# A change to a kernel

A Trainium2 kernel in raw Bass. Each change is traced through the code before it is run; then its result is given, and at the end why.

## The inputs

From the reference program:

~~~python
D_MODEL = 1024
BATCH = 1
SEQ = 256
DEPTH = 2
CHUNK = 64
HEAD_DIM = 64
N_SELF_HEADS = 12
N_DIFF_HEADS = 6
N_MEM_HEADS = 4
N_MEM = 256
SELF_WIDTH = N_SELF_HEADS * HEAD_DIM
MEM_WIDTH = N_MEM_HEADS * HEAD_DIM
IN_WIDTH = 3 * SELF_WIDTH + MEM_WIDTH
LEFT_CHUNKS = 8
BAND = (LEFT_CHUNKS + 1) * CHUNK
REL_CLIP = 128
N_REL = 2 * REL_CLIP + 1
Q_BLOCK = 128
D_FF = 2816
ROPE_THETA = 10000.0
EPS = 1e-6
NEG_INF = -1e30
N_MIXERS = 2
N_A_LAYERS = (DEPTH + 1) // 2
N_B_LAYERS = DEPTH // 2
DEPTH_2 = 1
N_MIXERS_2 = 3
N_LAYERS_A = len(range(0, DEPTH_2, N_MIXERS_2))
N_LAYERS_B = len(range(1, DEPTH_2, N_MIXERS_2))
N_LAYERS_C = len(range(2, DEPTH_2, N_MIXERS_2))
DEEPNORM_ALPHA = (2.0 * DEPTH_2) ** 0.25
DEEPNORM_BETA = (8.0 * DEPTH_2) ** -0.25
LN_EPS = 1e-5
A_HEADS = 8
A_HEAD_DIM = D_MODEL // A_HEADS
MOBA_BLOCK = 256
MOBA_TOPK = 3
MOBA_Q_CHUNK = 16
REL_BUCKETS = 32
REL_MAX_DIST = 128
B_GROUPS = 8
B_WIDTH = 2 * D_MODEL
B_CHUNK = 128
C_HEADS = 4
C_CHUNK = 64
def setup_inputs(seed=0):
    out = dict(first_inputs(seed))
    for name, value in second_inputs(seed + 1).items():
        if name != "x":
            out[name + "_2"] = value
    return out
def setup_inputs(seed=0):
    import zlib
    import numpy as np
    out = dict(_drawn_inputs(seed))
    spreads = {}
    factors = {'mem_norm': 6.696,
     'mem_q_norm': 8.0,
     'mem_k_norm': 8.0,
     'a_q_norm': 4.641,
     'a_k_norm': 6.18,
     'b_q_norm': 2.953,
     'b_k_norm': 2.827,
     'b_lambda_k1': 2.8,
     'b_lambda_k2': 2.752,
     'b_subln': 3.146,
     'moe_b_router_2': 2.833,
     'moe_b_gate_up_2': 8.0,
     'moe_b_down_2': 8.0}
    for name, (base, spread) in spreads.items():
        noise = np.random.default_rng([zlib.crc32(name.encode()), seed]).standard_normal(out[name].shape)
        drawn = base * np.exp(spread * noise) if base else spread * noise
        out[name] = __import__('jax').numpy.asarray(drawn.astype(out[name].dtype))
    for name, factor in factors.items():
        out[name] = (out[name] * factor).astype(out[name].dtype)
    return out
~~~

## The kernel

This version passes the check below. Parts that the changes do not touch are left out, as marked.

~~~python
from contextlib import ExitStack
import math
import numpy as np
import concourse.bass as bass
from concourse import mybir
F32 = mybir.dt.float32
F32R = mybir.dt.float32r
BF16 = mybir.dt.bfloat16
I32 = mybir.dt.int32
ALU = mybir.AluOpType
ACT = mybir.ActivationFunctionType
AX = mybir.AxisListType
P = 128
# ... lines 14 to 17 left out
HD = 64
# ... lines 19 to 38 left out
RAW = 6
# ... lines 40 to 55 left out
RING = 8
# ... lines 57 to 60 left out
def n_diff(groups, n):
    return sum(g["diff"] for g in groups[:n + 1])
def build(nc, a, out):
    with ExitStack() as ctx:
        sem = lambda name: ctx.enter_context(nc.semaphore(name))
        def sb(name, shape, dt=F32, stack=ctx):
            return stack.enter_context(nc.sbuf_tensor("sb_" + name, shape, dt))
# ... lines 68 to 75 left out
        nat, more_raw = nat_more[:, 0, :].rearrange("p (b d) -> p b d", b=TB), nat_more[:, 1, :]
# ... lines 77 to 89 left out
        ang = sb("ang", [P, 5, TB * 32])
# ... lines 91 to 122 left out
        sums = sb("sums", [P, TB, 32], stack=att)
# ... lines 124 to 137 left out
        iota_row, before, ones = masks[:, 0:P], masks[:, P:2 * P], masks[:, 2 * P:3 * P]
# ... lines 139 to 159 left out
            raw[:, 0:2, :], raw[:, 2:4, :], late_raw[:], nat_more[:], raw[:, 4:6, :], w_free[:, 0:2, :], w_free[:, 2:4, :],
            w_free[:, 4:6, :])]
        ln1 = slots[4][:, 0:CH].rearrange("p (a d) -> p a d", a=2)
        moe.close()
        turned_rows.close()
        halves = (slice(0, SLOTS), slice(SLOTS, P))
        ps = ctx.enter_context(nc.psum_tensor("ps", [P, 8, 512], F32))
        qk_flat = qkT[:].rearrange("p a b -> p (a b)")
        rel_rows = probT[:].rearrange("p a b c -> p (a b c)")
        strip = more_raw.rearrange("p (h w) -> p h w", h=8)
        mem = prob[:].rearrange("p a b c -> p (a b c)").rearrange("p (b d) -> p b d", b=TB)
        ext = nc.dram_tensor("ext", (3, 12, 512), F32)
        raw_loaded = [sem(f"raw_loaded{i}") for i in range(RAW)]
        hi_made, lo_made, chunk_used = sem("hi_made"), sem("lo_made"), sem("chunk_used")
        x_loaded, ident_loaded, rows_loaded = sem("x_loaded"), sem("ident_loaded"), sem("rows_loaded")
        small_loaded = sem("small_loaded")
        up_limited = sem("up_limited")
        flip_loaded = sem("flip_loaded")
        bias_loaded, bias_step, bias_made = sem("bias_loaded"), sem("bias_step"), sem("bias_made")
        gcol_turned, qscale_made = sem("gcol_turned"), sem("qscale_made")
        squared, std_made, rstd_made, normed = sem("squared"), sem("std_made"), sem("rstd_made"), sem("normed")
        eps_made, down_half, out_half, out_added = (
            sem("eps_made"), sem("down_half"), sem("out_half"), sem("out_added"))
        turned, turn_hi, turn_lo = sem("turned"), sem("turn_hi"), sem("turn_lo")
        sig_made, gated_made, act_made = sem("sig_made"), sem("gated_made"), sem("act_made")
        act_hi, act_lo = sem("act_hi"), sem("act_lo")
        x_updated = sem("x_updated")
        mem_loaded, proj_read = sem("mem_loaded"), sem("proj_read")
        rel_loaded, ext_turned, ext_rows, ext_made, ext_copied, ext_stored, strip_loaded, strip_ready = (
            sem("rel_loaded"), sem("ext_turned"), sem("ext_rows"), sem("ext_made"), sem("ext_copied"),
            sem("ext_stored"), sem("strip_loaded"), sem("strip_ready"))
        mask_made = sem("mask_made")
        head_step, head_ms, head_std, heads_ready = (sem("head_step"), sem("head_ms"), sem("head_std"),
                                                     sem("heads_ready"))
        qk_turned, tiles_copied, q_copied, k_copied = (sem("qk_turned"), sem("tiles_copied"), sem("q_copied"),
                                                       sem("k_copied"))
        scored, max_made, prob_made, total_read, mixed, probT_turned, probT_made, pv_done, o_made = (
# ... lines 197 to 202 stand in the diff
        moe_loaded, wr_cut, wr_ready, logits_done, logits_copied, logits_folded = (
            sem("moe_loaded"), sem("wr_cut"), sem("wr_ready"), sem("logits_done"), sem("logits_copied"),
            sem("logits_folded"))
        route_step, chosen_made, shifted, route_exp, crowd_done, crowd_made = (
            sem("route_step"), sem("chosen_made"), sem("shifted"), sem("route_exp"), sem("crowd_done"),
            sem("crowd_made"))
        xn_hi_made, xn_lo_made = sem("xn_hi_made"), sem("xn_lo_made")
        scale_made, residual_added = sem("scale_made"), sem("residual_added")
        picked, gathered = sem("picked"), sem("gathered")
        m_sig_made, m_g_made, m_gu_made, m_act_made = (sem("m_sig_made"), sem("m_g_made"), sem("m_gu_made"),
                                                       sem("m_act_made"))
        gate_read, up_read = sem("gate_read"), sem("up_read")
        folded, pickT_turned, pickT_made = sem("folded"), sem("pickT_turned"), sem("pickT_made")
        gates_made, quad_gates_made, gates_turned, gates_copied, down_bias_loaded, down_bias_added = (
            sem("gates_made"), sem("quad_gates_made"), sem("gates_turned"), sem("gates_copied"), sem("down_bias_loaded"),
            sem("down_bias_added"))
        y_hi_made, y_lo_made, last_scattered, ln1_loaded = (
            sem("y_hi_made"), sem("y_lo_made"), sem("last_scattered"), sem("ln1_loaded"))
        out_stored = sem("out_stored")
        sel_made, xs_made = sem("sel_made"), sem("xs_made")
        slot_loaded = [sem(f"slot_loaded{k}") for k in range(RING)]
        block = ctx.enter_context(nc.Block())
        c_ffn1 = lambda i: i * LAYER_C
        c_kv = lambda i: i * LAYER_C + FFN_C
        c_in = lambda i: c_kv(i) + KV_C
        c_out = lambda i: c_in(i) + IN_C
        c_ffn2 = lambda i: c_out(i) + OUT_C
        c_moba = 2 * LAYER_C
        c_moba_out = c_moba + MOBA_IN_C
        round_laps = lambda r: (ROUND_C // RING) * r
        step_t = lambda s: 4 + EXPERT_C * s
        used_no = lambda t, laps: MOE_C0 + t + 1 + RING * laps
        loaded_no = lambda t, laps: 16 * (t // RING + 1) + 16 * laps
        g_kv, g_in, g_out = (lambda i: 8 * i), (lambda i: 8 * i + 1), (lambda i: 8 * i + 6)
        g_moba, g_moba_out = 16, 22
        u_layer, u_moba = (lambda i: 8 * i), 16
        T_FFN1, T_MEM, T_MIX, T_O, T_FFN2 = range(5)
# ... lines 240 to 243 left out
        def attention_groups(kind):
            groups = []
            if kind != "moba":
                groups = [dict(b=b, nk=TB, qk=[(12 + h // 2, 14 + h // 2, h % 2) for h in range(4)], bias=None,
                               dv=HD, v=("kvm", 256), o=SELF_W, n=4, diff=False) for b in range(TB)]
            order = [(b, h0) for b in (1, 0) for h0 in (0, 4, 8)]
            if kind == "rel":
                order = [(b, h0) for b in (1, 0) for h0 in (0, 4)] + [(b, 8) for b in (1, 0)]
            if kind == "moba":
                for b in (1, 0):
                    for h0 in (0, 4):
                        groups.append(dict(b=b, nk=b + 1, qk=[(h, 8 + h, None) for h in range(h0, h0 + 4)],
                                           bias=(h0, 4), dv=P, v=("pr", 2 * D + h0 * P), o=h0 * P, n=4, diff=False))
            else:
                for b, h0 in order:
                    qk = [(h // 2, 6 + h // 2, h % 2) for h in range(h0, h0 + 4)]
                    if kind == "rel":
                        groups.append(dict(b=b, nk=b + 1, qk=qk, bias=(h0, 4), dv=HD, v=("pr", 2 * SELF_W + h0 * HD),
                                           o=h0 * HD, n=4, diff=False))
                    else:
                        groups.append(dict(b=b, nk=b + 1, qk=qk, bias=(0, 1), dv=2 * HD, v=("pr", 2 * SELF_W + h0 * HD),
                                           o=h0 * HD, n=2, diff=True))
            return groups
# ... lines 267 to 275 left out
        def row_by_distance(heads):
            return rel_rows[0:heads, 512:1024]
        @block.sync
        def _(sp):
            def load_chunk(c, src, laps=0, shape=None):
                if c >= RAW or not isinstance(laps, int):
                    sp.wait_ge(lo_made, LAP * laps + (c - RAW + 1))
                dst = raw[:, c % RAW, :].rearrange("p (a n) -> p a n", a=shape)
                sp.dma_start(dst, src).then_inc(raw_loaded[c % RAW], 16)
# ... lines 285 to 308 left out
            def store_rows(n, heads):
                sp.wait_ge(ext_copied, n + 1)
                sp.dma_start(ext[n, 0:heads, :], row_by_distance(heads)).then_inc(ext_stored, 16)
                sp.wait_ge(ext_stored, 16 * (n + 1))
            def load_strips(n, dst, h0, heads):
                for h in range(heads):
                    src = bass.AP(ext, (n * 12 + h0 + h) * 512, [[1, P], [1, REL_W]])
                    sp.dma_start(dst[:, h, :], src).then_inc(strip_loaded, 16)
# ... lines 317 to 337 left out
            for i in range(2):
# ... lines 339 to 350 left out
                if i == 0:
                    sp.wait_ge(chunk_used, c_out(0))
                    load_strips(0, strip_b, 8, 4)
                    sp.wait_ge(o_made, u_layer(1))
                    sp.dma_start(mem, tok(a["mem"][0])).then_inc(mem_loaded, 16)
                ffn_chunks(c_ffn2(i), a["ffn2_w_gate"][i], a["ffn2_w_up"][i], a["ffn2_w_down"][i])
            sp.wait_ge(o_made, u_moba)
# ... lines 358 to 364 left out
            def expert_chunk(part, e, j, t, laps=0):
# ... lines 366 to 372 left out
                dst = slots[t % RING].rearrange("p (a n) -> p a n", a=4 if part == "down" else 2)
                sp.dma_start(dst, src).then_inc(slot_loaded[t % RING], 16)
# ... lines 375 to 384 left out
            sp.wait_ge(o_made, u_moba + 4)
# ... lines 386 to 431 left out
        def _(pool):
# ... lines 433 to 435 left out
            for t in range(2):
                src = qk_flat[0:96, t * D:(t + 1) * D]
                part = qk_flat[0:96, 3 * D:3 * D + 512].bitcast(BF16)
                if t == 1:
                    pool.tensor_scalar(src, src, 1.0, None, ALU.add).then_inc(bias_step, 1)
# ... lines 441 to 471 left out
            pool.tensor_scalar(grow[:], ident[:], ALPHA, None, ALU.mult).then_inc(scale_made, 1)
        @block.scalar
        def _(sc):
# ... lines 475 to 481 left out
            def norm(n, t, src, ready=None):
                warm(ACT.Sqrt)
                if t:
                    sc.wait_ge(turned, 4 * t)
                for b in range(TB):
                    if ready:
                        sc.wait_ge(*ready[b])
                    sc.activation(nat[:, b, :], src[:, b, :], ACT.Square,
                                  accum_out=stat[:, b:b + 1]).then_inc(squared, 1)
                    sc.wait_ge(squared, TB * n + b + 1)
                    sc.activation(stat[:, 4 + b:5 + b], stat[:, b:b + 1], ACT.Sqrt, bias=stat[:, 14:15],
# ... lines 493 to 525 left out
            def project(g0, c0, order, dst, during=None, heads_of=None, before_second=None, before_read=None):
                for n, col in enumerate(order):
# ... lines 528 to 531 left out
                        cut(c + AHEAD)
                    if n and heads_of is not None:
                        head_roots(heads_of, n)
                    if late:
                        cut(c + AHEAD)
                    if before_second:
                        before_second(n)
                    if ahead:
                        cut(c + 1 + AHEAD)
                    if during:
                        during()
                    if before_read:
                        before_read(n)
                    if dst is None:
                        continue
                    sc.wait_ge(chunk_used, c + 2)
                    bank = 4 + 2 * (g % 2)
                    ins = sc.activation(dst[:, :, 512 * col:512 * (col + 1)], ps[:, bank:bank + 2, :], ACT.Copy)
                    if heads_of is not None and 1 <= n <= 3:
                        sq = head_squares(heads_of).rearrange("p (b w) -> p b w", b=TB)
                        ins = sc.activation(sq, ps[:, bank:bank + 2, :], ACT.Square)
                    ins.then_inc(proj_read, 1)
            def tile_copies(w, kind, tiles, pairs_before):
                for m, tile in enumerate(tiles):
                    t = tile % 8
                    sc.wait_ge(qk_turned, 8 * w + pairs_before + m // 2 + 1)
                    src = ps[:, t // 2, (t % 2) * S:(t % 2 + 1) * S]
                    if is_key(kind, tile):
                        ins = sc.activation(qkT[:, tile, :], src, ACT.Copy)
                    elif tile >= 12:
                        ins = sc.activation(qkT[:, tile, :], src, ACT.Identity, scale=qscale[:, w:w + 1])
                    elif kind == "rel":
                        ins = sc.activation(qkT[:, tile, :], src, ACT.Identity, scale=qscale[:, 2:3])
                    else:
                        ins = sc.activation(qkT[:, tile, :], src, ACT.Copy, scale=HD ** -0.5)
                    ins.then_inc(tiles_copied, 1)
            def moba_keys():
                for t in range(8):
                    sc.wait_ge(qk_turned, 8 * 2 + 4 + t // 2 + 1)
                    sc.activation(qkT[:, 8 + t, :], ps[:, t // 2, (t % 2) * S:(t % 2 + 1) * S],
                                  ACT.Copy).then_inc(k_copied, 1)
            def attend(u0, groups, later_tiles=None, ending=None):
                def exps(n):
                    g, u, p = groups[n], u0 + n, (u0 + n) % 2
                    sc.wait_ge(max_made, u + 1)
                    for h in range(4):
                        src = ps[:, 2 * p + h % 2, (h // 2) * S:(h // 2) * S + g["nk"] * P]
# ... lines 579 to 584 stand in the diff
                def remainder():
                    sc.wait_ge(ext_stored, 16)
                    if u0 == 0:
                        sc.wait_ge(heads_ready, 4)
                    for n in range(len(groups)):
                        g, u = groups[n], u0 + n
                        sc.wait_ge(probT_turned, u + 1)
                        if u:
                            sc.wait_ge(pv_done, u)
                        m = g["n"] * g["nk"] * P
                        sc.activation(probT[:].rearrange("p a b c -> p (a b c)")[:, 0:m],
                                      ps[:, 4:6, :].rearrange("p a b -> p (a b)")[:, 0:m],
                                      ACT.Copy).then_inc(probT_made, 1)
                        if n == 0 and later_tiles:
                            later_tiles()
                        if n + 2 < len(groups):
# ... lines 601 to 606 stand in the diff
                sc.wait_ge(ln_var, n + 1)
                sc.activation(stat[:, 4:6], stat[:, 2:4], ACT.Sqrt).then_inc(ln_std, 1)
            def head_roots(i, n):
                s0 = head_sums(n)
                sc.wait_ge(head_ms, 4 * i + n)
                sc.activation(sums[:, :, s0:s0 + 8], sums[:, :, s0:s0 + 8], ACT.Sqrt).then_inc(head_std, 1)
            def angles():
                sc.wait_ge(lam_step, 4)
                sc.activation(lam[:, 2:4], lam[:, 0:2], ACT.Exp).then_inc(lam_exp, 1)
                sc.wait_ge(trig_step, TRIG_STEPS)
                sc.activation(trig[:, :, 0, :], ang[:, 3, :].rearrange("p (b f) -> p b f", b=TB), ACT.Sin).then_inc(trig_sin, 1)
                sc.activation(trig[:, :, 1, :], ang[:, 2, :].rearrange("p (b f) -> p b f", b=TB), ACT.Sin).then_inc(trig_sin, 1)
            def memory_norm(i):
                sc.wait_ge(mem_loaded, 16 * (i + 1))
                norm(n_of(i, T_MEM), t_of(i, T_MEM), mem)
            sc.wait_ge(eps_made, 1)
            for i in range(2):
                kind = ("rel", "diff")[i]
                rows = lambda n: [(x_updated, n + b) for b in range(TB)]
                norm(n_of(i, T_FFN1), t_of(i, T_FFN1), x, rows(3) if i else [(x_loaded, 16)] * TB)
                if i == 0:
                    cut(0)
                    sc.wait_ge(qscale_made, 1)
                turn(t_of(i, T_FFN1), gain0[T_FFN1] + 8 * i)
                if i == 0:
                    cut(1)
                ffn_phase(2 * i, c_ffn1(i), lambda: memory_norm(i), lambda: turn(t_of(i, T_MEM), gain0[T_MEM] + 8 * i))
                norm(n_of(i, T_MIX), t_of(i, T_MIX), x, rows(4 * i + 1))
                cut(c_in(i))
                cut(c_in(i) + 1)
                turn(t_of(i, T_MIX), gain0[T_MIX] + 8 * i, 2, range(2))
                sc.wait_ge(chunk_used, c_kv(i) + 2)
                sc.activation(kvm[:], ps[:, 0:2, :], ACT.Copy).then_inc(proj_read, 1)
                turn(t_of(i, T_MIX), gain0[T_MIX] + 8 * i, 2, range(2, 4))
                def later_tiles():
                    tile_copies(i, kind, range(8, 12), 6)
                def sub_root(b):
                    sc.wait_ge(sub_ms, 2 - b)
                    sc.activation(sums[:, b, 0:6], sums[:, b, 0:6], ACT.Sqrt).then_inc(sub_std, 1)
                def first_root():
                    warm(ACT.Sqrt)
                opening, remainder = attend(u_layer(i), attention_groups(kind), later_tiles, first_root if i == 1 else None)
                def between(n):
                    if n == 2:
                        tile_copies(i, kind, range(12, 16), 0)
                    elif n == 3:
                        opening()
                    elif n == 4:
                        tile_copies(i, kind, range(8), 2)
                project(g_in(i), c_in(i), IN_ORDER, pr_view("rel"), heads_of=i, before_read=between)
                remainder()
                if i == 1:
                    sub_root(1)
                    sub_root(0)
                turn(t_of(i, T_O))
                project(g_out(i), c_out(i), range(2), None)
                norm(n_of(i, T_FFN2), t_of(i, T_FFN2), x, ((out_added, i + 1), (proj_read, g_out(i) + 2)))
                turn(t_of(i, T_FFN2), gain0[T_FFN2] + 8 * i)
                ffn_phase(2 * i + 1, c_ffn2(i), angles if i == 0 else None)
            turn(t_moba)
            opening, remainder = attend(u_moba, attention_groups("moba"))
            project(g_moba, c_moba, range(6), pr_view("moba"), before_read=lambda n: moba_keys() if n == 4 else None,
                    before_second=lambda n: opening() if n == 5 else None)
            remainder()
            turn(t_moba_o)
            project(g_moba_out, c_moba_out, range(2), None)
            sc.wait_ge(moe_loaded, MOE_LOADS)
            sc.activation(wr2[:, :, 0, :], wr[:], ACT.Copy).then_inc(wr_cut, 1)
            layer_norm(0)
            turn(t_moe)
            for b in range(TB):
                sc.activation(xn_hi[:, b, :], x[:, b, :], ACT.Copy).then_inc(xn_hi_made, 1)
            warm(ACT.Exp)
            sc.wait_ge(logits_done, 1)
            sc.activation(lgT[:], ps[0:2 * N_E, 0, 0:S], ACT.Copy).then_inc(logits_copied, 1)
            sc.wait_ge(shifted, TB)
            sc.activation(share[:], share[:], ACT.Exp).then_inc(route_exp, 1)
            def read_gate(t, laps):
                sc.wait_ge(chunk_used, used_no(t, laps))
                sc.activation(h_rows[:, 0, :], ps[:, 0, :], ACT.Copy).then_inc(gate_read, 1)
            def gate_rows(e):
                sc.wait_ge(folded, 2 * e + 1)
                sc.activation(m_sig, ps[:, 3, :], ACT.Sigmoid, scale=SWIGLU_ALPHA).then_inc(m_sig_made, 1)
                sc.activation(m_g, ps[:, 3, :], ACT.Copy).then_inc(m_g_made, 1)
            def turned_picks(e, par):
                sc.wait_ge(pickT_turned, e + 1)
                sc.activation(pickT[:], ps[:, 3, 0:S], ACT.Copy)
                sc.activation(slot_gate[:, par:par + 1], ps[:, 3, S:S + 1], ACT.Copy).then_inc(pickT_made, 1)
            def outputs(e, par, t, laps):
                sc.wait_ge(pickT_made, e + 1)
                sc.wait_ge(chunk_used, used_no(t, laps))
                sc.activation(y_hi[:], ps[:, 2, :], ACT.Identity, scale=slot_gate[:, par:par + 1]).then_inc(y_hi_made, 1)
            def step(base, s, laps):
                e, t = base + s, step_t(s)
                read_gate(t - 1, laps)
# ... lines 702 to 733 left out
        def _(ve):
# ... lines 735 to 738 left out
            def norm(n, src):
                for b in range(TB):
# ... lines 741 to 743 left out
                    ve.tensor_scalar(nat[:, b, :], src[:, b, :], stat[:, 6 + b:7 + b], None, ALU.mult).then_inc(normed, 1)
            def turn(t, gain=None, base=0, part=range(4)):
                for q in part:
# ... lines 747 to 751 left out
                    else:
                        for k in (2 * q, 2 * q + 1):
                            ins = ve.scalar_tensor_tensor(
                                out=xT_lo[:, k, :], in0=ps[:, base + q, (k % 2) * S:(k % 2 + 1) * S],
                                scalar=gcol[:, gain + k:gain + k + 1], in1=xT_hi[:, k, :].bitcast(F32),
                                op0=ALU.mult, op1=ALU.subtract)
                        ins.then_inc(turn_lo, 1)
            def ffn_step(g, c, slot, laps=0):
                ve.wait_ge(sig_made, g + 1)
                ve.tensor_tensor(gated[:, slot, :], ps[:, 2 * slot, :], sig[:, slot, :], ALU.mult).then_inc(gated_made, 1)
                ve.wait_ge(gated_made, g + 1)
                ve.wait_ge(chunk_used, c + 2 + LAP * laps)
                ve.tensor_tensor(act[:, slot, :], ps[:, 2 * slot + 1, :], gated[:, slot, :], ALU.mult).then_inc(act_made, 1)
# ... lines 765 to 767 left out
            def ffn_phase(f, c0, other=None, last=None):
# ... lines 769 to 783 left out
                for b in range(TB):
                    ve.wait_ge(*((down_half, f + 1), (chunk_used, c0 + FFN_C))[b])
                    ve.scalar_tensor_tensor(out=x[:, b, :], in0=ps[:, 4 + 2 * b:6 + 2 * b, :].rearrange("p a b -> p (a b)"),
                                            scalar=0.5, in1=x[:, b, :], op0=ALU.mult, op1=ALU.add).then_inc(x_updated, 1)
            def project(g0, c0, n_groups, add=None, heads_of=None, stats=False, before_heads=None, before_second=None,
                        after_cuts=None, outs_before=0):
                for n in range(n_groups):
# ... lines 791 to 807 left out
                    if add is None:
                        continue
                    bank = 4 + 2 * (g % 2)
                    if n == n_groups - 1:
                        for b in range(TB):
                            ve.wait_ge(*((out_half, outs_before + 1), (chunk_used, c + 2))[b])
                            cols = x[:, b, 512 * n:512 * (n + 1)]
                            ve.scalar_tensor_tensor(out=cols, in0=cols, scalar=add, in1=ps[:, bank + b, :], op0=ALU.mult,
                                                    op1=ALU.add).then_inc((out_added, proj_read)[b], 1)
# ... lines 817 to 822 left out
                    ve.scalar_tensor_tensor(out=cols, in0=cols, scalar=add, in1=ps[:, bank:bank + 2, :],
                                            op0=ALU.mult, op1=ALU.add).then_inc(proj_read, 1)
# ... lines 825 to 828 left out
            def heads(t, n):
                return t.rearrange("p (h d) -> p h d", h=n)
            head_steps = [0]
            def head_norms(i, n):
# ... lines 833 to 842 left out
                squares = head_squares(i).rearrange("p (a b w) -> p a b w", a=len(spans), b=TB)
                cross = more_raw[:, 1024:2048].rearrange("p (b w) -> p b w", b=TB)
                ve.wait_ge(proj_read, g_in(i) + n)
                if n == 1:
                    if i == 0:
                        ve.wait_ge(ext_stored, 16)
                    for m, (src, c0, k, s1) in enumerate(spans):
                        rows = src[:, :, c0:c0 + k * HD]
                        step(ve.tensor_tensor(squares[:, m], rows, rows, ALU.mult))
                    all_steps()
                for m, (src, c0, k, s1) in enumerate(spans):
                    step(ve.tensor_reduce(sums[:, :, s1:s1 + k], by_head(squares[:, m], k), AX.X, ALU.add))
                all_steps()
                eight = sums[:, :, s0:s0 + 8]
                ve.tensor_scalar(eight, eight, 1.0 / HD, EPS, ALU.mult, ALU.add).then_inc(head_ms, 1)
# ... lines 858 to 860 left out
                for src, c0, k, s1 in spans:
                    rows = by_head(src[:, :, c0:c0 + k * HD], k)
                    over = sums[:, :, s1:s1 + k].unsqueeze(3).to_broadcast([P, TB, k, HD])
                    step(ve.tensor_tensor(rows, rows, over, ALU.mult))
                if i == 1 and n > 1:
# ... lines 866 to 872 left out
                    for c0, k, w in spans:
                        step(ve.tensor_tensor(part(cross, c0 - 512 * col, k), part(v, c0, k), table(1, w, k), ALU.mult))
                    all_steps()
                    for c0, k, w in spans:
                        step(ve.tensor_tensor(part(v, c0, k), part(v, c0, k), table(0, w, k), ALU.mult))
                    all_steps()
                    both, crossed = part(v, 512 * col, 8), part(cross, 0, 8)
                    h0, h1 = slice(0, HD // 2), slice(HD // 2, HD)
                    step(ve.tensor_tensor(both[:, :, :, h0], both[:, :, :, h0], crossed[:, :, :, h1], ALU.subtract))
                    step(ve.tensor_tensor(both[:, :, :, h1], both[:, :, :, h1], crossed[:, :, :, h0], ALU.add))
                all_steps()
                ve.memset(stat[:, 13:14], 0.0).then_inc(heads_ready, 1)
            def moba_queries():
                for t in range(8):
                    ve.wait_ge(qk_turned, 8 * 2 + t // 2 + 1)
                    ve.tensor_scalar(qkT[:, t, :], ps[:, t // 2, (t % 2) * S:(t % 2 + 1) * S], P ** -0.5, None,
                                     ALU.mult).then_inc(q_copied, 1)
            def attend(u0, groups):
                def lead(n):
                    g, u, p = groups[n], u0 + n, (u0 + n) % 2
                    ve.wait_ge(scored, u + 1)
                    s = ps[:, 2 * p:2 * p + 2, :].rearrange("p a (c k) -> p c a k", c=2)
                    for c in range(2):
                        ins = ve.tensor_reduce(soft[:, p, 2 * c:2 * c + 2], s[:, c, :, 0:g["nk"] * P], AX.X, ALU.max, negate=True)
                    ins.then_inc(max_made, 1)
                def follow(n):
                    g, u, p = groups[n], u0 + n, (u0 + n) % 2
                    ve.wait_ge(prob_made, u + 1)
                    if n >= 2:
                        ve.wait_ge(o_made, u - 1)
                    ve.reciprocal(soft[:, p, 8:12], soft[:, p, 4:8]).then_inc(total_read, 1)
                    ve.wait_ge(total_read, u + 1)
                    if g["diff"]:
                        m, keys = n_diff(groups, n), slice(0, g["nk"] * P)
                        for h in range(2):
                            ve.tensor_scalar(soft[:, p, 12 + h:13 + h], soft[:, p, 9 + 2 * h:10 + 2 * h],
                                             lam[:, 5:6], None, ALU.mult).then_inc(mixed, 1)
                        ve.wait_ge(mixed, 6 * m - 4)
                        for h in range(2):
                            ve.tensor_scalar(prob[:, p, 2 * h + 1, keys], prob[:, p, 2 * h + 1, keys],
                                             soft[:, p, 12 + h:13 + h], None, ALU.mult).then_inc(mixed, 1)
                        ve.wait_ge(mixed, 6 * m - 2)
                        for h in range(2):
                            ve.scalar_tensor_tensor(out=prob[:, p, 2 * h, keys], in0=prob[:, p, 2 * h, keys],
                                                    scalar=soft[:, p, 8 + 2 * h:9 + 2 * h], in1=prob[:, p, 2 * h + 1, keys],
                                                    op0=ALU.mult, op1=ALU.subtract).then_inc(mixed, 1)
                def outputs(n):
                    g, u, p = groups[n], u0 + n, (u0 + n) % 2
                    ve.wait_ge(pv_done, u + 1)
                    k, dv = g["n"], g["dv"]
                    dst = nat[:, g["b"], g["o"]:g["o"] + k * dv]
# ... lines 924 to 935 stand in the diff
                def opening():
                    lead(0)
                    lead(1)
                def remainder():
                    for n in range(len(groups) + 1):
                        if n < len(groups):
                            follow(n)
                        if n + 2 < len(groups):
                            lead(n + 2)
                        if n:
                            outputs(n - 1)
                            if groups[n - 1]["diff"] and n >= 7:
# ... lines 948 to 959 stand in the diff
                                                  in1=bc[:, 384:512], op0=ALU.mult, op1=ALU.mult)
                ins.then_inc(sub_normed, 1)
            def layer_norm(n):
                scale, shift = (ln0[:, 0, :], ln0[:, 1, :]) if n == 0 else (ln1[:, 0, :], ln1[:, 1, :])
                ve.wait_ge(ln_step, 4 * (n + 1) + 2 * TB * n)
                for b in range(TB):
                    ins = ve.bn_aggr(mean_var[:, b, :], row_stats[:, b].rearrange("p a b -> p (a b)"))
                    ins.then_inc(ln_step, 1)
                ve.wait_ge(ln_step, 4 * (n + 1) + 2 * TB * n + TB)
                ve.tensor_scalar(stat[:, 2:4], mean_var[:, :, 1], LN_EPS, None, ALU.add).then_inc(ln_var, 1)
                if n == 1:
                    ve.wait_ge(ln1_loaded, 16 * 2)
                for b in range(TB):
                    src = x[:, b, :] if n == 0 else ps[:, 4 + 2 * b:6 + 2 * b, :].rearrange("p a b -> p (a b)")
                    ve.scalar_tensor_tensor(out=x[:, b, :], in0=src, scalar=mean_var[:, b, 0:1],
                                            in1=scale, op0=ALU.subtract, op1=ALU.mult).then_inc(ln_step, 1)
                    if b == 0:
                        ve.wait_ge(ln_std, n + 1)
                        ve.reciprocal(stat[:, 6:8], stat[:, 4:6]).then_inc(rstd_made, 1)
                        ve.wait_ge(rstd_made, TB * 8 + n + 1)
                    ve.wait_ge(ln_step, 4 * (n + 1) + 2 * TB * n + TB + b + 1)
                    ve.scalar_tensor_tensor(out=x[:, b, :], in0=x[:, b, :], scalar=stat[:, 6 + b:7 + b],
                                            in1=shift, op0=ALU.mult, op1=ALU.add).then_inc(ln_rows, 1)
            ve.wait_ge(gcol_turned, 1)
            ve.tensor_copy(gcol[:, 0:70], ps[:, 0, 0:70]).then_inc(qscale_made, 1)
            ve.wait_ge(qscale_made, 1)
            for n, (q, k) in enumerate(((64, 66), (65, 67), (68, 69))):
                ve.scalar_tensor_tensor(out=qscale[:, n:n + 1], in0=gcol[:, q:q + 1], scalar=HD ** -0.5,
                                        in1=gcol[:, k:k + 1], op0=ALU.mult, op1=ALU.mult).then_inc(qscale_made, 1)
            ve.wait_ge(qscale_made, 4)
            def angles():
                ve.wait_ge(small_loaded, 16 * 9)
                for n in range(2):
                    ve.tensor_tensor(ang[:, n, 0:HD], bc[:, 128 * n:128 * n + 64], bc[:, 128 * n + 64:128 * n + 128],
                                     ALU.mult).then_inc(lam_step, 1)
                    ve.wait_ge(lam_step, 2 * n + 1)
                    ve.tensor_reduce(lam[:, n:n + 1], ang[:, n, 0:HD], AX.X, ALU.add).then_inc(lam_step, 1)
                ve.wait_ge(lam_exp, 1)
                ve.tensor_tensor(lam[:, 4:5], lam[:, 2:3], lam[:, 3:4], ALU.subtract).then_inc(lam_step, 1)
                ve.wait_ge(lam_step, 5)
                ve.tensor_scalar(lam[:, 5:6], lam[:, 4:5], LAMBDA_INIT, None, ALU.add).then_inc(lam_step, 1)
# ... lines 1001 to 1006 left out
                for b in range(TB):
                    step(ve.tensor_scalar(ang[:, 0, 32 * b:32 * b + 32], inv_row[:], pos_f[:, b:b + 1], None, ALU.mult))
                step(ve.tensor_scalar(ang[:, 1, :], ang[:, 0, :], 1.0 / (2 * math.pi), None, ALU.mult))
                step(ve.tensor_copy(turns_i[:], ang[:, 1, :]))
                step(ve.tensor_copy(ang[:, 1, :], turns_i[:]))
# ... lines 1012 to 1015 left out
                for c in (c1, c2, c3):
                    step(ve.scalar_tensor_tensor(out=ang[:, 2, :], in0=ang[:, 1, :], scalar=-c, in1=ang[:, src, :],
                                                 op0=ALU.mult, op1=ALU.add))
                    src = 2
                step(ve.tensor_scalar(ang[:, 3, :], ang[:, 2, :], math.pi / 2, None, ALU.add))
                for k in (2, 3):
                    for bound, op, off in ((math.pi, ALU.is_gt, -2 * math.pi), (-math.pi, ALU.is_lt, 2 * math.pi)):
                        step(ve.tensor_scalar(ang[:, 4, :], ang[:, k, :], bound, off, op, ALU.mult))
                        step(ve.tensor_tensor(ang[:, k, :], ang[:, k, :], ang[:, 4, :], ALU.add))
                    step(ve.tensor_scalar(ang[:, k, :], ang[:, k, :], PI_BELOW, -PI_BELOW, ALU.min, ALU.max))
                assert t[0] == TRIG_STEPS
                ve.wait_ge(lam_step, 6)
                ve.tensor_scalar(bc[:, 384:512], bc[:, 384:512], 1.0 - LAMBDA_INIT, None, ALU.mult).then_inc(lam_step, 1)
                ve.wait_ge(trig_sin, 2)
                for t in range(2):
                    for b in range(TB):
                        ve.tensor_tensor(turn_by[:, t, b].rearrange("p w (h d) -> p (w h) d", h=2),
                                         bc[:, 4 * HD:6 * HD].rearrange("p (h d) -> p h d", h=4),
                                         trig[:, b, t, :].unsqueeze(1).to_broadcast([P, 4, 32]), ALU.mult).then_inc(trig_gains, 1)
            for i in range(2):
                kind = ("rel", "diff")[i]
# ... lines 1037 to 1046 left out
                if i == 0:
                    ve.wait_ge(ext_turned, 1)
                    ve.tensor_copy(ang[:, 0, 0:24], ps[:, 7, 0:24]).then_inc(ext_made, 1)
# ... lines 1050 to 1058 left out
                project(g_out(i), c_out(i), 2, add=1.0, outs_before=i)
# ... lines 1060 to 1072 left out
            project(g_moba_out, c_moba_out, 2, add=ALPHA, stats=True, outs_before=2)
# ... lines 1074 to 1082 left out
            def route(*steps):
                for ins in steps:
                    ins.then_inc(route_step, 1)
                r[0] += len(steps)
# ... lines 1087 to 1089 left out
            route(ve.tensor_tensor(lg[:], ps[:, 0, S:S + TB * N_E].rearrange("p (b e) -> p b e", b=TB),
                                   lg_row[:].unsqueeze(1).to_broadcast([P, TB, N_E]), ALU.add))
# ... lines 1092 to 1100 left out
            route(ve.scalar_tensor_tensor(out=counted[:], in0=counts[:, 0:TB * N_E].rearrange("p (b e) -> p b e", b=TB),
                                          scalar=1.0, in1=chosen[:], op0=ALU.add, op1=ALU.mult))
            route(*[ve.tensor_scalar(place[:, :, N_E * k:N_E * (k + 1)], counted[:], float(-1 - k * SLOTS), None, ALU.add)
                    for k in range(ROUNDS)])
            def picks(par, e, e_in_round):
# ... lines 1106 to 1111 left out
                ve.tensor_tensor(sel[:, par, :, :], ones[0:96, 0:SLOTS].unsqueeze(1).to_broadcast([96, 4, SLOTS]),
                                 onehot96[:, bass.ds(e_in_round, 4)].unsqueeze(2).to_broadcast([96, 4, SLOTS]),
                                 ALU.mult).then_inc(sel_made, 1)
# ... lines 1115 to 1123 left out
            def activations(e):
# ... lines 1125 to 1128 left out
                ve.scalar_tensor_tensor(out=m_u, in0=m_g, scalar=LIMIT, in1=m_u, op0=ALU.min,
                                        op1=ALU.mult).then_inc(m_gu_made, 1)
                ve.wait_ge(m_gu_made, e + 1)
                ve.scalar_tensor_tensor(out=m_u, in0=m_sig, scalar=SIG_LIMIT, in1=m_u, op0=ALU.min,
                                        op1=ALU.mult).then_inc(m_act_made, 1)
            def outputs(e, par):
                ve.wait_ge(y_hi_made, e + 1)
                ve.scalar_tensor_tensor(out=y_lo[:], in0=ps[:, 2, :],
                                        scalar=slot_gate[:, par:par + 1], in1=y_hi[:].bitcast(F32),
                                        op0=ALU.mult, op1=ALU.subtract).then_inc(y_lo_made, 1)
            def gates():
                ve.wait_ge(route_exp, 1)
                route(ve.tensor_tensor(share[:], share[:], chosen[:], ALU.mult))
                route(ve.tensor_reduce(share_sum[:], share[:], AX.X, ALU.add))
                route(ve.reciprocal(share_sum[:], share_sum[:]))
                for b in range(TB):
                    ins = ve.tensor_scalar(gate[:, b, :].rearrange("p (k e) -> p k e", k=ROUNDS),
                                           share[:, b, :].unsqueeze(1).to_broadcast([P, ROUNDS, N_E]),
                                           share_sum[:, b:b + 1], None, ALU.mult)
                ins.then_inc(gates_made, 1)
                ve.wait_ge(gates_made, 1)
            def crowds():
                route(ve.tensor_reduce(crowd[:, N_E:N_E + 1], counts[:, TB * N_E:(TB + 1) * N_E], AX.X, ALU.max))
                route(ve.tensor_scalar(crowd[:, N_E + 1:N_E + 2], crowd[:, N_E:N_E + 1], float(SLOTS), None, ALU.is_gt))
                for k in range(2, ROUNDS):
                    route(ve.scalar_tensor_tensor(out=crowd[:, N_E + k:N_E + k + 1], in0=crowd[:, N_E:N_E + 1],
                                                  scalar=float(k * SLOTS), in1=crowd[:, N_E + k - 1:N_E + k],
                                                  op0=ALU.is_gt, op1=ALU.add))
# ... lines 1157 to 1213 left out
        def _(pe):
# ... lines 1215 to 1318 left out
            def attend(u0, groups, kind, w):
                def scores(n):
                    g, u, p = groups[n], u0 + n, (u0 + n) % 2
# ... lines 1322 to 1334 left out
                    for pair in ((0, 1), (2, 3)):
# ... lines 1336 to 1340 left out
                        for h in pair:
                            if g["bias"]:
                                h0, _ = g["bias"]
                                m0 = P if g["b"] == 0 else 0
                                if kind == "diff":
                                    ins = pe.matmul(at(h), flip_bf[:], chunk_mask[:, m0:m0 + nk], start=False, stop=True)
                                else:
                                    row = strip[:, h0 + h, m0:m0 + nk] if h0 < 8 else strip_b[:, h, m0:m0 + nk]
                                    ins = pe.matmul(at(h), flip[:], row, start=False, stop=True)
                    ins.then_inc(scored, 1)
                def values(n):
                    g, u, p = groups[n], u0 + n, (u0 + n) % 2
                    if g["diff"]:
                        pe.wait_ge(mixed, 6 * n_diff(groups, n))
# ... lines 1355 to 1358 left out
                    for h in range(g["n"]):
                        row = 2 * h if g["diff"] else h
# ... lines 1361 to 1365 left out
                def outputs(n):
                    g, u, p = groups[n], u0 + n, (u0 + n) % 2
                    pe.wait_ge(probT_made, u + 1)
                    if n >= 2:
                        pe.wait_ge(o_made, u - 1)
# ... lines 1371 to 1382 left out
                g_last_diff = groups[-1]["diff"]
# ... lines 1384 to 1387 left out
                def remainder(later_tiles=None, first_block=None):
                    for n in range(len(groups)):
# ... lines 1390 to 1396 left out
                        if n and n + 3 < len(groups):
                            scores(n + 3)
                        if n == len(groups) - 1:
                            pe.wait_ge(prob_made, u0 + len(groups))
# ... lines 1401 to 1414 left out
            for i in range(2):
                kind = ("rel", "diff")[i]
                if i == 1:
                    keep_busy(NORM_FILL, 3)
                turn(nat, normed, TB * n_of(i, T_FFN1) + 1)
                ffn_phase(2 * i, c_ffn1(i), t_of(i, T_FFN1), lambda: turn(nat, normed, TB * n_of(i, T_MEM) + 1))
                def mix_rows(n, h):
# ... lines 1422 to 1432 left out
                    turn(nat, normed, TB * n_of(i, T_MIX) + 1, base=2)
                    if i == 0:
                        pe.wait_ge(ext_made, 1)
                        for k in range(2):
                            ins = pe.matmul(ps[0:12, 7, :], ang[:, 0, 12 * k:12 * k + 12],
# ... lines 1438 to 1459 left out
                rows_made = (o_made, u_layer(i) + 7) if i == 0 else (sub_normed, 1)
                project(g_in(i), c_in(i), 5, t_of(i, T_MIX), between)
                remainder(later_tiles, lambda: turn(nat, *rows_made, (1,), last=0))
                pe.wait_ge(o_made, u_layer(i) + 8)
                turn(nat, rows_made[0], rows_made[1] + 1, (0,), last=0)
                project(g_out(i), c_out(i), 2, t_of(i, T_O), half=True)
                keep_busy(NORM_FILL, 3)
                turn(nat, normed, TB * n_of(i, T_FFN2) + 1)
# ... lines 1468 to 1487 left out
            remainder(None, lambda: turn(nat, o_made, u_moba + 2, (1,), last=0))
            turn(nat, o_made, u_moba + 4, (0,), last=0)
# ... lines 1490 to 1708 left out
~~~

## The check

Each version is built for the chip and then run in the instruction-level simulator with its race detector on. The run must end, and the outputs must be finite and agree with the reference within bounds. A version can fail by a data race, a semaphore race, a deadlock, NaN or inf, wrong values, a read of memory that it has not written, or a refusal by the build. The simulator fills memory that was never written with NaN and refuses most reads of bytes that still belong to an earlier tile. The race detector takes semaphore waits and drains, with what follows from them, as order. Queue order serves between TensorE's matmuls and transposes, except in the row-tile case below; on another engine it does not order a compute instruction's write after an earlier compute instruction's read, whatever the distance. It also counts as data races, when nothing orders them, two engines on one PSUM bank and 32-partition quadrant, reads included; two matmuls from different row tiles of one tiling mode into one bank and quadrant; and two Pool instructions in which different Q7 cores both read or both write the same 16 partitions, the cores being counted from each operand's start partition. A wait on an engine's compute instruction covers its earlier compute instructions. Most reads of SBUF or PSUM bytes last written under another tensor's name are refused, padding included.

## Change 1, to the kernel above

~~~diff
--- before.py
+++ after.py
@@ -197,6 +197,7 @@
             sem("scored"), sem("max_made"), sem("prob_made"), sem("total_read"),
             sem("mixed"), sem("probT_turned"), sem("probT_made"), sem("pv_done"), sem("o_made"))
         sub_step, sub_ms, sub_std, sub_normed = sem("sub_step"), sem("sub_ms"), sem("sub_std"), sem("sub_normed")
+        sub_squared = sem("sub_squared")
         lam_step, lam_exp, trig_step, trig_sin, trig_gains = (sem("lam_step"), sem("lam_exp"), sem("trig_step"),
                                                               sem("trig_sin"), sem("trig_gains"))
         ln_step, ln_var, ln_std, ln_rows = sem("ln_step"), sem("ln_var"), sem("ln_std"), sem("ln_rows")
@@ -579,6 +580,16 @@
                         ins = sc.activation(prob[:, p, h, 0:g["nk"] * P], src, ACT.Exp, bias=soft[:, p, h:h + 1],
                                             accum_out=soft[:, p, 4 + h:5 + h])
                     ins.then_inc(prob_made, 1)
+                def squares(n):
+                    g, u = groups[n], u0 + n
+                    sc.wait_ge(o_made, u + 1)
+                    if n_diff(groups, n) > 1:
+                        sc.wait_ge(sub_squared, n_diff(groups, n) - 1)
+                    h0, sq = g["o"] // P, ang[:].rearrange("p a b -> p (a b)")
+                    for h in range(2):
+                        ins = sc.activation(sq[:, h * P:(h + 1) * P], nat[:, g["b"], (h0 + h) * P:(h0 + h + 1) * P],
+                                            ACT.Square, accum_out=sums[:, g["b"], h0 + h:h0 + h + 1])
+                    ins.then_inc(sub_squared, 1)
                 def opening():
                     exps(0)
                     exps(1)
@@ -601,6 +612,10 @@
                             exps(n + 2)
                         elif n + 2 == len(groups) and ending:
                             ending()
+                        if n and groups[n - 1]["diff"]:
+                            squares(n - 1)
+                    if groups[-1]["diff"]:
+                        squares(len(groups) - 1)
                 return opening, remainder
             def layer_norm(n):
                 warm(ACT.Sqrt)
@@ -924,12 +939,6 @@
                     src = ps[:, 6 + p, 0:k * dv]
                     if g["diff"]:
                         ve.tensor_copy(dst, src).then_inc(o_made, 1)
-                        m, h0 = n_diff(groups, n), g["o"] // P
-                        sq = ang[:].rearrange("p a b -> p (a b)")[:, 0:2 * P]
-                        ve.wait_ge(o_made, u + 1)
-                        ve.tensor_tensor(sq, dst, dst, ALU.mult).then_inc(sub_step, 1)
-                        ve.wait_ge(sub_step, 2 * m - 1 + (m > 5))
-                        ve.tensor_reduce(sums[:, g["b"], h0:h0 + 2], heads(sq, 2), AX.X, ALU.add).then_inc(sub_step, 1)
                     else:
                         ve.tensor_tensor(heads(dst, k), heads(src, k),
                                          soft[:, p, 8:12].unsqueeze(2).to_broadcast([P, k, dv]), ALU.mult).then_inc(o_made, 1)
@@ -948,12 +957,11 @@
                                 sub_norm(8 - n)
                 return opening, remainder
             def sub_norm(b):
-                steps = (13, 10)[b]
-                ve.wait_ge(sub_step, steps)
+                ve.wait_ge(sub_squared, (6, 3)[b])
                 ve.tensor_scalar(sums[:, b, 0:6], sums[:, b, 0:6], 1.0 / P, EPS, ALU.mult, ALU.add).then_inc(sub_ms, 1)
                 ve.wait_ge(sub_std, 2 - b)
                 ve.reciprocal(sums[:, b, 0:6], sums[:, b, 0:6]).then_inc(sub_step, 1)
-                ve.wait_ge(sub_step, steps + 1)
+                ve.wait_ge(sub_step, 2 - b)
                 for h in range(6):
                     view = nat[:, b, h * P:(h + 1) * P]
                     ins = ve.scalar_tensor_tensor(out=view, in0=view, scalar=sums[:, b, h:h + 1],
~~~

### Trace

1. The diff, hunk by hunk.
 - Semaphores: `sub_squared` is added.
 - ScalarE `attend`: new `squares(n)` waits on `o_made` and on `sub_squared`. It runs two Square activations that read `nat`, write `ang` flat columns 0:256, and put accumulator outputs in two columns of `sums[:, b, 0:6]`. The second increments `sub_squared`.
 - ScalarE `remainder`: `squares(n - 1)` follows `exps(n + 2)` or `ending()`, and `squares(len(groups) - 1)` follows the loop.
 - VectorE `outputs`: the multiply into `ang`, the reduce into `sums` and two `sub_step` increments per diff group are removed.
 - VectorE `sub_norm`: the first wait becomes `sub_squared` >= 6 or 3, and the wait after the reciprocal becomes `sub_step` >= `2 - b`.

2. Group numbers for layer 1. `attention_groups("diff")` gives two memory groups (n = 0, 1) and then six diff groups. Of these, n = 2, 3, 4 have b = 1 with o = 0, 256, 512, and n = 5, 6, 7 have b = 0 with the same o. `u_layer(1)` is 8, so u runs from 8 to 15. `n_diff` gives 1 at n = 2, 3 at n = 4 and 6 at n = 7. `g["o"] // P` gives 0, 2, 4, and h adds 0 or 1, so each b fills columns 0 to 5. The value indices match what the removed reduce wrote.

3. Are the operands legal? `nat[:, b, 128 columns]` and `ang` are SBUF. `ang` is [P, 5, 64], 320 columns flat, and the largest column used is 255. The accumulator output is a [P, 1] column of `sums`, the same form as `accum_out=stat[:, b:b + 1]` in `norm`. The Trainium skill's ScalarE page says ACTIVATE can give an accumulator output, and its activation tables page says it sums the fp32 results along the free dimension. Nothing here offends the build.

4. Does a square race with older uses of `ang` and `sums`? The first trip is squares(2), which waits `o_made` >= 11. That is VectorE's `ve.tensor_copy(dst, src).then_inc(o_made, 1)` for u = 10. All of VectorE's head-norm reads of `sums` stand earlier in its stream, and a wait on an engine's compute instruction covers its earlier compute instructions. ScalarE's own Sin reads of `ang` rows 2 and 3 are closed through `ve.wait_ge(trig_sin, 2)`, which VectorE passed long before. The copy that fills `nat` is itself the instruction waited on, so these bytes are both written and ordered.

5. Does one square group race with the next over the `ang` scratch? squares(3) has m = 2 and waits `sub_squared` >= 1, squares(4) waits 2, and squares(7) waits 5. The two activations of a group use columns 0:128 and 128:256, which are disjoint, and the increment sits on the second. The line `sc.wait_ge(sub_squared, n_diff(groups, n) - 1)` orders the reuse.

6. The new counts in `sub_norm`. For b = 1, `(6, 3)[1]` is 3, which is squares(2), (3) and (4). For b = 0 it is 6. With the two increments per group gone, `sub_step` is incremented only by the reciprocals: 1 after b = 1 and 2 after b = 0, matching `2 - b`. The counts agree.

7. Can the loop run in its middle? Take ScalarE's trip n = 3. It does the probT copy for u = 11 and exps(5), then squares(2), which waits `o_made` >= 11. VectorE does outputs(2) on its own trip n = 3, after follow(3) and lead(5). follow(3) needs `prob_made` 12, which exps(3) gave on ScalarE's trip 1. outputs(2) needs `pv_done` 11, which rests on `probT_made` 11 from ScalarE's trip 2. Most of TensorE's `remainder` is left out, but no printed wait asks for a later ScalarE action. The trip goes through, and trips 4 to 6 have the same distances.

8. The end on VectorE. Its loop runs n = 0 to 8. At n = 7 it does follow(7) and outputs(6), the latter raising `o_made` to 15. Then `if groups[n - 1]["diff"] and n >= 7:` calls `sub_norm(8 - n)`, which is sub_norm(1). At n = 8 it does outputs(7), which raises `o_made` to 16, and then sub_norm(0). The removed constant confirms this order: `(13, 10)[1]` is 10, two steps for each of the five diff groups up to n = 6. So sub_norm(1) stands before outputs(7).

9. What does sub_norm(1) wait for? `ve.wait_ge(sub_squared, (6, 3)[b])` needs 3, which squares(4) gives on ScalarE's trip 5, so it passes. The tensor_scalar raises `sub_ms` to 1. Then `ve.wait_ge(sub_std, 2 - b)` needs `sub_std` >= 1. That increment comes only from ScalarE's `sub_root(1)`.

10. Where does ScalarE issue `sub_root(1)`? The main stream has `remainder()` and then `if i == 1: sub_root(1)`. `remainder` now does squares(6) on trip 7, which waits `o_made` >= 15. VectorE supplies that before sub_norm(1), so it passes. After the loop comes `if groups[-1]["diff"]: squares(len(groups) - 1)`, which is squares(7) with u = 15: `sc.wait_ge(o_made, 16)`.

11. Could anything else bring `o_made` to 16? It rises once per group: layer 0 takes it to 8, and layer 1's groups 0 to 6 to 15. The sixteenth increment is VectorE's outputs(7). VectorE stands in sub_norm(1) at `sub_std` >= 1, before outputs(7). ScalarE stands at `o_made` >= 16, before `sub_root(1)`. Each waits on an instruction behind the other's wait in an in-order stream. The PSUM and TensorE pages call both queues strict FIFO, so neither later instruction can overtake.

12. Is there a way out through the `ending` hook? It is `first_root`, which only calls `warm(ACT.Sqrt)`. The printed `sub_root` calls both stand after `remainder()`. In the old code ScalarE left its loop without waiting for group 7's output, so `sub_root(1)` could be reached while VectorE waited; the added tail call removes that. The cycle depends on no timing.

13. The remaining places. Layer 0 and moba have no diff groups, so `squares` is never called there and `groups[-1]["diff"]` is False. VectorE's later writes to `nat` for b = 1 follow `sub_squared` >= 3, and those for b = 0 follow 6, so they would be ordered after the square reads. No race is met before layer 1's end.

14. Weighing. Indices, operands and scratch ordering hold, and nothing printed fails before the end of layer 1's attention. There VectorE's sub_norm(1) needs `sub_std` 1 from ScalarE, while ScalarE's squares(7) needs `o_made` 16 from VectorE's outputs(7), on every schedule. The forecast is a deadlock.

Verdict before the run: it deadlocks (chance of passing: 2 in 100).

### Result

The version deadlocked.

~~~text
DeadlockException: Deadlock detected!
simulate(): machine quiescent with 33 timeline(s) still parked — deadlock:
  core 0 I-14913: parked on SemWait { wait: SyncWait { sync_type: semaphore, id: 96, ant_name: Some("barrier_Pool_Activation_PE_DVE_SP_gather"), wait_mode: sem_ge_imm, wait_value: Some(4), wait_reg: None }, receive_overhead_ns: 8 }
  core 0 I-2039: parked on SemWait { wait: SyncWait { sync_type: semaphore, id: 164, ant_name: Some("o_made"), wait_mode: sem_ge_imm, wait_value: Some(16), wait_reg: None }, receive_overhead_ns: 4 }
  core 0 I-3855: parked on SemWait { wait: SyncWait { sync_type: semaphore, id: 167, ant_name: Some("sub_std"), wait_mode: sem_ge_imm, wait_value: Some(1), wait_reg: None }, receive_overhead_ns: 7 }
[cut]
~~~

## Trying a fix

Step 11 found this fault: in the cut message, I-2039 waits for `o_made` 16, ScalarE's squares(7), and I-3855 for `sub_std` 1, VectorE's sub_norm(1). The repair must issue `sub_root(1)` before squares(7), and keep `sub_root(0)` after it.

~~~diff
--- before.py
+++ after.py
@@ -594,5 +594,5 @@
                     exps(0)
                     exps(1)
-                def remainder():
+                def remainder(before_last=None):
                     sc.wait_ge(ext_stored, 16)
                     if u0 == 0:
@@ -616,4 +616,5 @@
                             squares(n - 1)
                     if groups[-1]["diff"]:
+                        before_last()
                         squares(len(groups) - 1)
                 return opening, remainder
@@ -670,7 +671,6 @@
                         tile_copies(i, kind, range(8), 2)
                 project(g_in(i), c_in(i), IN_ORDER, pr_view("rel"), heads_of=i, before_read=between)
-                remainder()
+                remainder(lambda: sub_root(1))
                 if i == 1:
-                    sub_root(1)
                     sub_root(0)
                 turn(t_of(i, T_O))
~~~

After squares(6), `sub_root(1)` can pass on `sub_ms` 1. VectorE then finishes sub_norm(1) and outputs(7), `o_made` reaches 16, and squares(7) brings `sub_squared` to 6 for sub_norm(0). No count changes, and the hook is called only where the last group is a diff group. What remains is a fault that the deadlock hid, perhaps in left-out TensorE turns or later uses of `ang`; that risk looks small. Chance of passing: 89 in 100.

The patched version passed the check.

The passing run confirms that `sub_root(1)` before the last `squares`, with `sub_root(0)` after it, clears the deadlock and that no race was hidden behind it; the patched version was not run on a chip. The patch cures the fault by reordering alone: it adds no wait and keeps all of the squares on ScalarE. The "must" above goes beyond the printed lines: they show that this order works, but not whether VectorE's sub_norm(1) could be moved behind outputs(7) instead, because the place of TensorE's turn that waits for `sub_normed` is among the left-out lines.

## Why change 1 failed

The deciding rule is strict FIFO order on ScalarE and VectorE, which the Trainium skill's PSUM and TensorE pages state: an instruction behind an unmet wait cannot overtake it. Before the change ScalarE's `remainder` held no wait on `o_made`, so `sub_root(1)` was reachable while VectorE stood in `sub_norm(1)`. A chip would hang as well: the cycle follows from semaphores and queue order, whatever the timing (not run).

The trace in hindsight. The forecast was right, and steps 8 to 11 decided it. The recount agrees: u from 8 to 15, `sub_squared` 3 and 6, `sub_step` 1 and 2. Step 7 rested partly on left-out TensorE lines; the message settles it, since ScalarE got through its loop and VectorE reached its trip n = 7. The races that steps 4, 5 and 13 closed are borne out in the checker by the patched version, which keeps those accesses.

To carry over. When work that waits on another engine's output moves onto an in-order engine, list what stands behind the new wait and check that the other engine needs none of it, directly or through a third engine, before giving that output, above all at the last trip of the loop.
